# Sample-state stage of the RWKV recurrence: value spreading moved to GpSimd, spread and state update interleaved per head, state stores moved to the following block

A Trainium2 kernel in raw Bass, reviewed for correctness before it was run.

## The reference

~~~python
import math
import jax, jax.numpy as jnp
from jax import lax
import numpy as np
D_MODEL = 1024
BATCH = 1
SEQ = 1024
DEPTH = 1
DEC_BATCH = 8
DEC_SEQ = 8
PAST_LEN = 4096
PAGE_SIZE = 128
A_HEADS = 6
A_HEAD_DIM = 64
A_WIDTH = A_HEADS * A_HEAD_DIM
DECAY_LORA = 64
ICLR_LORA = 64
GATE_LORA = 128
A_COLS = 3 * A_WIDTH + DECAY_LORA + ICLR_LORA + GATE_LORA
B_HEADS = 6
B_NOPE_DIM = 64
B_ROPE_DIM = 32
B_V_DIM = 64
B_WIDTH = B_HEADS * B_V_DIM
KV_RANK = 256
ROPE_BASE = 10000.0
B_COLS = B_HEADS * (B_NOPE_DIM + B_ROPE_DIM) + KV_RANK + B_ROPE_DIM
Q_BLOCK = 128
C_GROUPS = 4
C_GROUP_DIM = 64
C_WIDTH = C_GROUPS * C_GROUP_DIM
POOL_WINDOWS = (2, 4, 8, 16)
POOL_PREFIX = 15
IN_COLS = A_COLS + B_COLS + C_WIDTH
D_FF = 2816
CONV_WIDTH = 3
NORM_EPS = 1e-6
GN_EPS = A_HEAD_DIM * 1e-5
kernel_name = 'hymba_rwkv7_mla_pool_convglu_step'
def rmsnorm(x, g):
    xf = x.astype(jnp.float32)
    y = xf * lax.rsqrt(jnp.mean(xf * xf, axis=-1, keepdims=True) + NORM_EPS)
    return (y * g.astype(jnp.float32)).astype(x.dtype)
def rope_tables(pos):
    inv = ROPE_BASE ** (-jnp.arange(0, B_ROPE_DIM, 2, dtype=jnp.float32) / B_ROPE_DIM)
    ang = pos.astype(jnp.float32)[:, None] * inv[None, :]
    return jnp.cos(ang), jnp.sin(ang)
def apply_rope(x, cos, sin):
    xf = x.astype(jnp.float32)
    h = xf.shape[-1] // 2
    x1, x2 = xf[..., :h], xf[..., h:]
    return jnp.concatenate([x1 * cos - x2 * sin, x1 * sin + x2 * cos], axis=-1).astype(x.dtype)
def rwkv7_mix(pa, shift_prev, wkv_prev, p):
    Bn, T, _ = pa.shape
    prev = jnp.concatenate([shift_prev[:, None].astype(pa.dtype), pa[:, :-1]], axis=1)
    s = (pa + (prev - pa) * p['mu_shift']).astype(jnp.float32)
    o1, o2, o3 = A_WIDTH, 2 * A_WIDTH, 3 * A_WIDTH
    o4 = o3 + DECAY_LORA
    o5 = o4 + ICLR_LORA
    r, k, v = s[..., :o1], s[..., o1:o2], s[..., o2:o3]
    wd, ad, gd = s[..., o3:o4], s[..., o4:o5], s[..., o5:]
    w_log = -jax.nn.softplus(-(p['decay_w0'] + jnp.tanh(wd) @ p['decay_w2'])) - 0.5
    decay = jnp.exp(-jnp.exp(w_log))
    a = jax.nn.sigmoid(p['iclr_a0'] + ad @ p['iclr_a2'])
    g = jax.nn.sigmoid(gd) @ p['gate_g2']
    hd = lambda t: t.reshape(Bn, T, A_HEADS, A_HEAD_DIM)
    kk = hd(k * p['k_k'])
    kk = kk * lax.rsqrt(jnp.maximum(jnp.sum(kk * kk, axis=-1, keepdims=True), 1e-24))
    k = k * (1.0 + (a - 1.0) * p['k_a'])
    rh, kh, vh, wh, ah = hd(r), hd(k), hd(v), hd(decay), hd(a)
    xs = tuple(jnp.moveaxis(t, 1, 0) for t in (rh, wh, kh, vh, -kk, kk * ah))
    def step(S, inp):
        r_t, w_t, k_t, v_t, a_t, b_t = inp
        sa = jnp.einsum('bhij,bhj->bhi', S, a_t)
        S = S * w_t[:, :, None, :] + sa[..., None] * b_t[:, :, None, :] + v_t[..., None] * k_t[:, :, None, :]
        return S, jnp.einsum('bhij,bhj->bhi', S, r_t)
    S_T, ys = lax.scan(step, wkv_prev.astype(jnp.float32), xs)
    y = jnp.moveaxis(ys, 0, 1)
    mu = jnp.mean(y, axis=-1, keepdims=True)
    var = jnp.mean(jnp.square(y - mu), axis=-1, keepdims=True)
    y = ((y - mu) * lax.rsqrt(var + GN_EPS)).reshape(Bn, T, A_WIDTH) * p['lnx_w'] + p['lnx_b']
    bonus = (jnp.sum(rh * kh * p['r_k'], axis=-1, keepdims=True) * vh).reshape(Bn, T, A_WIDTH)
    out = (y + bonus) * g
    return out.astype(pa.dtype), pa[:, -1], S_T
def mla_mix(pb, pos, past, p):
    Bn, T, _ = pb.shape
    qn_end = B_HEADS * B_NOPE_DIM
    qr_end = qn_end + B_HEADS * B_ROPE_DIM
    c_end = qr_end + KV_RANK
    q_nope = pb[..., :qn_end].reshape(Bn, T, B_HEADS, B_NOPE_DIM)
    q_rope = pb[..., qn_end:qr_end].reshape(Bn, T, B_HEADS, B_ROPE_DIM)
    ckv = rmsnorm(pb[..., qr_end:c_end], p['kv_norm_g'])
    cos, sin = rope_tables(pos)
    q_rope = apply_rope(q_rope, cos[:, None], sin[:, None])
    kr = apply_rope(pb[..., c_end:], cos, sin)
    q_lat = jnp.einsum('bthd,chd->bthc', q_nope, p['w_uk'])
    scale = (B_NOPE_DIM + B_ROPE_DIM) ** -0.5
    f32 = jnp.float32
    if past is None:
        nb = T // Q_BLOCK
        blocks = lambda t: jnp.moveaxis(t.reshape((Bn, nb, Q_BLOCK) + t.shape[2:]), 1, 0)
        def attend(blk):
            ql, qr, qp = blk
            sc = (jnp.einsum('bqhc,bkc->bhqk', ql, ckv, preferred_element_type=f32)
                  + jnp.einsum('bqhr,bkr->bhqk', qr, kr, preferred_element_type=f32)) * scale
            sc = jnp.where(pos[None, :] <= qp[:, None], sc, -jnp.inf)
            pr = jax.nn.softmax(sc, axis=-1)
            return jnp.einsum('bhqk,bkc->bqhc', pr, ckv.astype(f32))
        o = lax.map(attend, (blocks(q_lat), blocks(q_rope), pos.reshape(nb, Q_BLOCK)))
        o_lat = jnp.moveaxis(o, 0, 1).reshape(Bn, T, B_HEADS, KV_RANK)
    else:
        ckv_past, kr_past = past
        L = ckv_past.shape[1]
        s_past = (jnp.einsum('bqhc,blc->bhql', q_lat, ckv_past, preferred_element_type=f32)
                  + jnp.einsum('bqhr,blr->bhql', q_rope, kr_past, preferred_element_type=f32)) * scale
        s_new = (jnp.einsum('bqhc,bkc->bhqk', q_lat, ckv, preferred_element_type=f32)
                 + jnp.einsum('bqhr,bkr->bhqk', q_rope, kr, preferred_element_type=f32)) * scale
        s_new = jnp.where(pos[None, :] <= pos[:, None], s_new, -jnp.inf)
        pr = jax.nn.softmax(jnp.concatenate([s_past, s_new], axis=-1), axis=-1)
        o_lat = (jnp.einsum('bhql,blc->bqhc', pr[..., :L], ckv_past.astype(f32))
                 + jnp.einsum('bhqk,bkc->bqhc', pr[..., L:], ckv.astype(f32)))
    out = jnp.einsum('bthc,chd->bthd', o_lat, p['w_uv']).reshape(Bn, T, B_WIDTH)
    return out.astype(pb.dtype), ckv, kr
def pool_mix(pc, pool_prev, pos, p):
    Bn, T, _ = pc.shape
    u = jnp.concatenate([pool_prev.astype(pc.dtype), pc], axis=1)
    uf = u.astype(jnp.float32)
    cs = jnp.concatenate([jnp.zeros((Bn, 1, C_WIDTH), jnp.float32), jnp.cumsum(uf, axis=1)], axis=1)
    end = cs[:, POOL_PREFIX + 1:]
    groups = []
    for gi, w in enumerate(POOL_WINDOWS):
        sl = slice(gi * C_GROUP_DIM, (gi + 1) * C_GROUP_DIM)
        start = cs[:, POOL_PREFIX + 1 - w:POOL_PREFIX + 1 - w + T, sl]
        cnt = jnp.minimum(pos + 1, w).astype(jnp.float32)[None, :, None]
        groups.append((end[..., sl] - start) / cnt - uf[:, POOL_PREFIX:, sl])
    d = jnp.stack(groups, axis=2)
    y = jnp.einsum('btgc,gcd->btgd', d, p['pool_w']).reshape(Bn, T, C_WIDTH) * p['pool_scale']
    return y.astype(pc.dtype), u[:, -POOL_PREFIX:]
def conv_ffn(xn, conv_prev, p):
    Bn, T, _ = xn.shape
    h = xn @ p['w_up']
    up, gate = h[..., :D_FF], h[..., D_FF:]
    gx = jnp.concatenate([conv_prev.astype(h.dtype), gate], axis=1)
    gc = p['conv_b'] + p['conv_w'][0] * gx[:, 0:T]
    for j in range(1, CONV_WIDTH):
        gc = gc + p['conv_w'][j] * gx[:, j:j + T]
    hh = jax.nn.silu(gc) * up
    return hh @ p['w_down'], gx[:, T:]
def decoder_layer(x, pos, shift_prev, wkv_prev, pool_prev, conv_prev, mla_past, p):
    xn = rmsnorm(x, p['g_mix'])
    proj = xn @ p['w_in']
    pa = proj[..., :A_COLS]
    pb = proj[..., A_COLS:A_COLS + B_COLS]
    pc = proj[..., A_COLS + B_COLS:]
    ya, shift_new, wkv_new = rwkv7_mix(pa, shift_prev, wkv_prev, p)
    yb, ckv_new, kr_new = mla_mix(pb, pos, mla_past, p)
    yc, pool_new = pool_mix(pc, pool_prev, pos, p)
    x = x + jnp.concatenate([ya, yb, yc], axis=-1) @ p['w_out']
    yf, conv_new = conv_ffn(rmsnorm(x, p['g_ffn']), conv_prev, p)
    x = x + yf
    return x, (ckv_new, kr_new, wkv_new, shift_new, pool_new, conv_new)
def stack_layers(outs, i):
    return jnp.stack([o[i] for o in outs], axis=0)
def setup_inputs(seed: int = 0) -> dict:
    key = jax.random.key(seed)
    ks = jax.random.split(key, 40)
    f32 = jnp.float32
    nrm = lambda k, shape, sc: jax.random.normal(k, shape, f32) * sc
    n_pages = PAST_LEN // PAGE_SIZE
    n_pool = (DEC_BATCH * n_pages * 5) // 4
    page_table = jax.random.permutation(ks[4], n_pool)[:DEC_BATCH * n_pages].reshape(DEC_BATCH, n_pages).astype(jnp.int32)
    return {
        'x_prompt': nrm(ks[0], (BATCH, SEQ, D_MODEL), 1.0),
        'x_sample': nrm(ks[1], (DEC_BATCH, DEC_SEQ, D_MODEL), 1.0),
        'cache_kv_latent': nrm(ks[2], (DEPTH, n_pool, PAGE_SIZE, KV_RANK), 1.0),
        'cache_k_rope': nrm(ks[3], (DEPTH, n_pool, PAGE_SIZE, B_ROPE_DIM), 1.0),
        'page_table': page_table,
        'state_wkv': nrm(ks[5], (DEPTH, DEC_BATCH, A_HEADS, A_HEAD_DIM, A_HEAD_DIM), 0.5),
        'state_shift': nrm(ks[6], (DEPTH, DEC_BATCH, A_COLS), 1.0),
        'state_pool': nrm(ks[7], (DEPTH, DEC_BATCH, POOL_PREFIX, C_WIDTH), 1.0),
        'state_conv': nrm(ks[8], (DEPTH, DEC_BATCH, CONV_WIDTH - 1, D_FF), 1.0),
        'norm_mix_g': 1.0 + nrm(ks[9], (DEPTH, D_MODEL), 0.05),
        'w_in': nrm(ks[10], (DEPTH, D_MODEL, IN_COLS), D_MODEL ** -0.5),
        'mu_shift': jax.random.uniform(ks[11], (DEPTH, A_COLS), f32),
        'decay_w0': -2.0 + nrm(ks[12], (DEPTH, A_WIDTH), 0.5),
        'decay_w2': nrm(ks[13], (DEPTH, DECAY_LORA, A_WIDTH), DECAY_LORA ** -0.5),
        'iclr_a0': nrm(ks[14], (DEPTH, A_WIDTH), 0.1),
        'iclr_a2': nrm(ks[15], (DEPTH, ICLR_LORA, A_WIDTH), ICLR_LORA ** -0.5),
        'gate_g2': nrm(ks[16], (DEPTH, GATE_LORA, A_WIDTH), GATE_LORA ** -0.5),
        'k_k': 0.85 + nrm(ks[17], (DEPTH, A_WIDTH), 0.05),
        'k_a': 1.0 + nrm(ks[18], (DEPTH, A_WIDTH), 0.05),
        'r_k': nrm(ks[19], (DEPTH, A_HEADS, A_HEAD_DIM), 0.1),
        'lnx_w': 1.0 + nrm(ks[20], (DEPTH, A_WIDTH), 0.05),
        'lnx_b': nrm(ks[21], (DEPTH, A_WIDTH), 0.02),
        'kv_norm_g': 1.0 + nrm(ks[22], (DEPTH, KV_RANK), 0.05),
        'w_uk': nrm(ks[23], (DEPTH, KV_RANK, B_HEADS, B_NOPE_DIM), KV_RANK ** -0.5),
        'w_uv': nrm(ks[24], (DEPTH, KV_RANK, B_HEADS, B_V_DIM), KV_RANK ** -0.5),
        'pool_w': nrm(ks[25], (DEPTH, C_GROUPS, C_GROUP_DIM, C_GROUP_DIM), C_GROUP_DIM ** -0.5),
        'pool_scale': 1.0 + nrm(ks[26], (DEPTH, C_WIDTH), 0.1),
        'w_out': nrm(ks[27], (DEPTH, D_MODEL, D_MODEL), D_MODEL ** -0.5),
        'norm_ffn_g': 1.0 + nrm(ks[28], (DEPTH, D_MODEL), 0.05),
        'w_up': nrm(ks[29], (DEPTH, D_MODEL, 2 * D_FF), D_MODEL ** -0.5),
        'conv_w': nrm(ks[30], (DEPTH, CONV_WIDTH, D_FF), CONV_WIDTH ** -0.5),
        'conv_b': nrm(ks[31], (DEPTH, D_FF), 0.02),
        'w_down': nrm(ks[32], (DEPTH, D_FF, D_MODEL), D_FF ** -0.5),
        'norm_final_g': 1.0 + nrm(ks[33], (D_MODEL,), 0.05),
    }
def reference(x_prompt, x_sample, cache_kv_latent, cache_k_rope, page_table, state_wkv, state_shift,
              state_pool, state_conv, norm_mix_g, w_in, mu_shift, decay_w0, decay_w2, iclr_a0, iclr_a2,
              gate_g2, k_k, k_a, r_k, lnx_w, lnx_b, kv_norm_g, w_uk, w_uv, pool_w, pool_scale, w_out,
              norm_ffn_g, w_up, conv_w, conv_b, w_down, norm_final_g):
    Bp, Tp, _ = x_prompt.shape
    Bs, Ts, _ = x_sample.shape
    past_len = page_table.shape[1] * PAGE_SIZE
    pos_p = jnp.arange(Tp, dtype=jnp.int32)
    pos_s = past_len + jnp.arange(Ts, dtype=jnp.int32)
    dt = x_prompt.dtype
    zero_shift = jnp.zeros((Bp, A_COLS), dt)
    zero_wkv = jnp.zeros((Bp, A_HEADS, A_HEAD_DIM, A_HEAD_DIM), jnp.float32)
    zero_pool = jnp.zeros((Bp, POOL_PREFIX, C_WIDTH), dt)
    zero_conv = jnp.zeros((Bp, CONV_WIDTH - 1, D_FF), dt)
    xp, xs = x_prompt, x_sample
    outs_p, outs_s = [], []
    for l in range(DEPTH):
        p = dict(g_mix=norm_mix_g[l], w_in=w_in[l], mu_shift=mu_shift[l], decay_w0=decay_w0[l],
                 decay_w2=decay_w2[l], iclr_a0=iclr_a0[l], iclr_a2=iclr_a2[l], gate_g2=gate_g2[l],
                 k_k=k_k[l], k_a=k_a[l], r_k=r_k[l], lnx_w=lnx_w[l], lnx_b=lnx_b[l],
                 kv_norm_g=kv_norm_g[l], w_uk=w_uk[l], w_uv=w_uv[l], pool_w=pool_w[l],
                 pool_scale=pool_scale[l], w_out=w_out[l], g_ffn=norm_ffn_g[l], w_up=w_up[l],
                 conv_w=conv_w[l], conv_b=conv_b[l], w_down=w_down[l])
        xp, st_p = decoder_layer(xp, pos_p, zero_shift, zero_wkv, zero_pool, zero_conv, None, p)
        ckv_past = cache_kv_latent[l][page_table].reshape(Bs, past_len, KV_RANK)
        kr_past = cache_k_rope[l][page_table].reshape(Bs, past_len, B_ROPE_DIM)
        xs, st_s = decoder_layer(xs, pos_s, state_shift[l], state_wkv[l], state_pool[l], state_conv[l],
                                 (ckv_past, kr_past), p)
        outs_p.append(st_p)
        outs_s.append(st_s)
    y_prompt = rmsnorm(xp, norm_final_g)
    y_sample = rmsnorm(xs, norm_final_g)
    return (y_prompt, y_sample,
            stack_layers(outs_p, 0), stack_layers(outs_p, 1), stack_layers(outs_p, 2),
            stack_layers(outs_p, 3), stack_layers(outs_p, 4), stack_layers(outs_p, 5),
            stack_layers(outs_s, 0), stack_layers(outs_s, 1), stack_layers(outs_s, 2),
            stack_layers(outs_s, 3), stack_layers(outs_s, 4), stack_layers(outs_s, 5))
_drawn_inputs = setup_inputs
def setup_inputs(seed=0):
    import zlib
    import numpy as np
    out = dict(_drawn_inputs(seed))
    spreads = {}
    factors = {'cache_kv_latent': 3.638,
     'cache_k_rope': 6.767,
     'k_k': 3.243,
     'lnx_w': 3.591,
     'lnx_b': 8.0,
     'conv_b': 6.088}
    for name, (base, spread) in spreads.items():
        noise = np.random.default_rng([zlib.crc32(name.encode()), seed]).standard_normal(out[name].shape)
        drawn = base * np.exp(spread * noise) if base else spread * noise
        out[name] = __import__('jax').numpy.asarray(drawn.astype(out[name].dtype))
    for name, factor in factors.items():
        out[name] = (out[name] * factor).astype(out[name].dtype)
    return out
~~~

## The kernel before

This version passed the check below.

Parts that the change does not touch are left out, as marked.

~~~python
from contextlib import ExitStack
import numpy as np
import concourse.bass as bass
from concourse import mybir
ALU = mybir.AluOpType
ACT = mybir.ActivationFunctionType
AX_X = mybir.AxisListType.X
F32 = mybir.dt.float32
F32R = mybir.dt.float32r
I32 = mybir.dt.int32
P = 128
D = 1024
KD = D // P
SEQ = 1024
NB = 8
TS = 8
NS = NB * TS
T = SEQ + NS
TT = (T + P - 1) // P
TPAD = TT * P
NPAGE = 32
PAGE = 128
NPOOL = 320
H = 6
HD = 64
AW = H * HD
A_COLS = 3 * AW + 256
A_TILES = A_COLS // P
RANK = 256
ROPE = 32
CW = 256
PRE = 15
DFF = 2816
FT = DFF // P
EPS = 1e-6
GN_EPS = HD * 1e-5
SCALE = float(HD + ROPE) ** -0.5
CHUNK = 64
DECAY = -float(np.exp(-0.5))
CH = [(0, 384), (384, 384), (768, 320)]
NEG = -1e30
OUT_SHAPES = [(1, SEQ, D), (NB, TS, D), (1, 1, SEQ, RANK), (1, 1, SEQ, ROPE), (1, 1, H, HD, HD), (1, 1, A_COLS),
              (1, 1, PRE, CW), (1, 1, 2, DFF), (1, NB, TS, RANK), (1, NB, TS, ROPE), (1, NB, H, HD, HD),
              (1, NB, A_COLS), (1, NB, PRE, CW), (1, NB, 2, DFF)]
VEC = {}
# ... lines 46 to 48 left out
NVEC = sum(n for _, n in VEC.values())
CONST = {}
# ... lines 51 to 54 left out
NCONST = sum(n for _, n in CONST.values())
def constants():
# ... lines 57 to 85 left out
    pos = np.concatenate([np.arange(SEQ), NPAGE * PAGE + np.tile(np.arange(TS), NB)]).astype(f)
    inv = (f(10000.0) ** (-np.arange(0, ROPE, 2, dtype=f) / f(ROPE))).astype(f)
    ang = (pos[:, None] * inv[None]).astype(f)
    rope = np.stack([np.tile(np.cos(ang).T, (8, 1)), np.tile(np.sin(ang).T, (8, 1))], 1).astype(f)
# ... lines 90 to 103 left out
def build(nc, I, outs, upto="all"):
# ... lines 105 to 107 left out
    with ctx:
        def sb(name, words, dt=F32, parts=P):
            return ctx.enter_context(nc.sbuf_tensor(name, [parts, words], dt))
        stage_sems = []
        def sem(name):
            stage_sems.append(nc.alloc_semaphore(name))
            return stage_sems[-1]
        YR = 6
        s_po, s_wo, s_co = (nc.alloc_semaphore(n) for n in ("pool_shift_out", "states_out", "history_out"))
        s_nat = [nc.alloc_semaphore(f"rows_out{i}") for i in range(2)]
        s_y = [nc.alloc_semaphore(f"final_out{i}") for i in range(YR)]
        s_xo = [nc.alloc_semaphore(f"x_spilled{i}") for i in range(3)]
        w_in_sem, s_w, s_wu = ([nc.alloc_semaphore(f"{n}{i}") for i in range(k)]
# ... lines 121 to 125 left out
        PS = [ctx.enter_context(nc.psum_tensor(f"bank{i}", [P, 512], F32)) for i in range(8)]
        R0 = 0
        RA = R0 + KD * T
        RS = RA + KD * T
        RC = RS + A_TILES * TPAD
        RW = RC + (NCONST + 7) // 8 * 8
        RM = RW + 4 * KD * P
        RK_ = RM + 1632
        WORK = 15296
# ... lines 135 to 149 left out
        spill = nc.dram_tensor("residual_spill", (P, KD, T), F32, kind="Internal").ap()
# ... lines 151 to 196 left out
        XR = A_TILES * TPAD - 3 * D
# ... lines 198 to 200 left out
        STATES_AT = 4
        cw = Carve()
        XS = 4
# ... lines 204 to 371 left out
        A, B = A_COLS, A_COLS + 864
# ... lines 373 to 382 left out
        LW = PRE + SEQ + NB * (PRE + TS)
        PW = 1 + SEQ + NB * (TS + 1)
# ... lines 385 to 573 left out
        with nc.Block() as block:
            @block.sync
            def _(sp):
# ... lines 577 to 591 left out
                for i in range(TT):
                    n = rows_of(i)
                    sp.wait_ge(n_cp, i + 1)
                    if i < TT - 1:
                        sp.dma_start(kv_p[0, 0, i * P:(i + 1) * P, :], nat[:, i % 2, 0:256]).then_inc(s_nat[i % 2], 16)
                        sp.dma_start(kr_p[0, 0, i * P:(i + 1) * P, :], nat[:, i % 2, 256:]).then_inc(s_nat[i % 2], 16)
                    else:
                        sp.dma_start(kv_s[0].rearrange("b t c -> (b t) c"), nat[0:n, i % 2, 0:256]).then_inc(s_nat[i % 2], 16)
                        sp.dma_start(kr_s[0].rearrange("b t c -> (b t) c"), nat[0:n, i % 2, 256:]).then_inc(s_nat[i % 2], 16)
                sp.wait_ge(s_po, 80)
            @block.scalar
# ... lines 603 to 639 left out
            def _(dve):
# ... lines 641 to 659 left out
                for i in range(TT):
                    n = rows_of(i)
                    dve.wait_ge(n_t, i + 1)
                    if i >= 2:
                        dve.wait_ge(s_nat[i % 2], 32 * (i // 2))
                    dve.tensor_copy(nat[0:n, i % 2, :], PS[6 + i % 2][0:n, 0:288]).then_inc(n_cp, 1)
                    if i == TT - 1:
                        dve.tensor_copy(ckv_new, PS[6 + i % 2][0:n, 0:RANK]).then_inc(n_cp, 1)
# ... lines 668 to 723 left out
        NX = NB // 2
        NG = NPAGE // 4
        NPT = NG + 1
        NL = 5
        EARLY = 2
# ... lines 729 to 736 left out
        s_pg, s_nm = nc.alloc_semaphore("page_table_in"), nc.alloc_semaphore("tables_in")
        s_k = [[nc.alloc_semaphore(f"rows_in{f}{i}") for i in range(NL)] for f in range(2)]
        s_kx = [nc.alloc_semaphore(f"rope_rows_in{i}") for i in range(NL)]
# ... lines 740 to 768 left out
        NQ = len(pairs)
# ... lines 770 to 818 left out
        with nc.Block() as block:
            @block.sync
            def _(sp):
                sp.dma_start(pages[0:1, :], I["page_table"].rearrange("b n -> (b n)").unsqueeze(0)).then_inc(s_pg, 16)
                for m in range(3):
                    if m >= 2:
# ... lines 825 to 856 left out
            def _(pe):
# ... lines 858 to 863 left out
                def keys(m):
                    take(("keys", m))
                    for half, b in enumerate(banks_of["keys", m]):
                        for k in range(2):
                            for f in range(2):
                                h = 2 * m + f
                                last = pe.matmul(PS[b][HD * f:HD * f + HD, :], w_uk[:, k, h * HD:(h + 1) * HD],
                                                 ckv[:, k, 512 * half:512 * half + 512], start=(k == 0),
                                                 stop=(k == 1), skip_group_check=True)
                        last.then_inc(keys_mm, 1)
                def scores(it):
# ... lines 875 to 882 left out
                    j = 2 * (m % 2) + f
                    for half, b in enumerate(banks_of["item", it]):
                        n = min(512, w - 512 * half)
                        last = pe.matmul(PS[b][:, 0:n], qcat[j][head_rows(f), i * P:(i + 1) * P],
                                         kcat[j][head_rows(f), 512 * half:512 * half + n], start=True, stop=True)
                    last.then_inc(sc_mm, 1)
                def turn(u):
# ... lines 890 to 935 left out
            def _(dve):
# ... lines 937 to 958 left out
                def recips(q):
                    two = slice(2 * q, 2 * q + 2)
                    dve.wait_ge(p_exp, 2 * q + 2)
                    src = stat_a[:, 2, two]
# ... lines 963 to 992 left out
            def _(act):
                def copy_keys(m):
                    for half, b in enumerate(banks_of["keys", m]):
                        act.wait_ge(keys_mm, 2 * m + half + 1)
                        for f in range(2):
                            rows = slice(HD * f, HD * f + HD)
                            nc.scalar.copy(kcat[2 * (m % 2) + f][rows, 512 * half:512 * half + 512],
                                           PS[b][rows, :]).then_inc(keys_cp, 1)
                def weights(it):
# ... lines 1002 to 1027 left out
        QN = NX * P
# ... lines 1029 to 1100 left out
        NSTEP = len(steps)
# ... lines 1102 to 1111 left out
        with nc.Block() as block:
# ... lines 1113 to 1125 left out
            def _(pe):
# ... lines 1127 to 1140 left out
                def dscores(s):
                    x, g = steps[s]
                    bank = PS[3 + s % 2]
                    if s >= 2:
                        pe.wait_ge(dp_exp, s - 1)
                    q = [(slice(HD * f, HD * f + HD), slice(x * P + HD * f, x * P + HD * f + HD)) for f in range(2)]
                    if g < NG:
                        j = x * NG + g
# ... lines 1149 to 1177 left out
                def dvalues(s, part_of):
# ... lines 1179 to 1184 left out
                    if g < NG:
                        j = x * NG + g
                        for r in (2 * part_of, 2 * part_of + 1):
                            for f in range(2):
                                rows = kslot[2 * (j % NL) + f]
                                last = pe.matmul(bank[HD * f:HD * f + HD, 0:RANK],
                                                 prT[:, s % 2, r * P + HD * f:r * P + HD * f + HD],
                                                 rows[:, r * RANK:(r + 1) * RANK], start=(r == 0), stop=(r == 3),
                                                 skip_group_check=True)
                    elif part_of == 1:
                        last = pe.matmul(bank[:, 0:RANK], prT[0:NS, s % 2, 0:P], ckv_new, start=True, stop=True)
                    if part_of == 1:
# ... lines 1197 to 1208 left out
                for s in range(NSTEP):
# ... lines 1210 to 1222 left out
                    if s >= 1:
                        dvalues(s - 1, 1)
                for half in range(2):
                    dvalues(NSTEP - 1, half)
                turn_joined(NX - 1)
                pe.wait_ge(j_cp, NX)
# ... lines 1229 to 1237 left out
            def _(dve):
# ... lines 1239 to 1298 left out
                for s in range(NSTEP):
                    x, g = steps[s]
                    following = s + 1 < NSTEP and steps[s + 1][1] < NG and steps[s + 1]
                    softmax_max(s)
                    for half in range(2):
                        if following:
                            copy_keys(following[0] * NG + following[1], half)
                    copy_weights(s)
                    if s >= 1:
# ... lines 1308 to 1368 left out
        AR = cw.take(3 * TT * 2 * P).rearrange("p (m i w t) -> p m i w t", m=3, i=TT, w=2)
# ... lines 1370 to 1391 left out
        with nc.Block() as block:
# ... lines 1393 to 1437 left out
            def _(pe):
# ... lines 1439 to 1448 left out
                def gates(m):
                    for w in range(2):
                        rows = slice(64 * w, 64 * w + 64)
                        for c, (t0, n) in enumerate(tch):
                            if m >= 1:
# ... lines 1454 to 1458 left out
                for m in range(3):
                    for c, (t0, n) in enumerate(tch):
                        u = 6 * m + c
                        if u >= 2:
                            pe.wait_ge(b_cp, u - 1)
                        rows = slice(32 * c, 32 * c + 32)
                        pe.matmul(PS[6 + u % 2][:, 0:n], heads_in[rows, m, 32:], norms[rows, 0:n], start=True,
                                  stop=True).then_inc(b_mm, 1)
# ... lines 1467 to 1548 left out
        def buf(h, b, i=0):
            if i % 2 and b < 2:
                return odd[:, h, b]
            return hb[:, h, b] if h < 5 else hb5[:, b]
        def nat(i, src, cols):
            assert cols.start // P == (cols.stop - 1) // P
            m, o = cols.start // P, cols.start % P
            return sT[:, src + m, i * P + o:i * P + o + cols.stop - cols.start]
        NQ, MP, XX, ND, PA, PB = range(6)
        NPT_ = TT - 1
        SOLVE = ["NQ", "MP", "NT", "MV", "P2", "T2", "P4", "T4", "P8", "T8", "AP", "ZT", "H1", "H2", "H3"]
        SOLVE_S = ["NQ", "MP", "NT", "MV", "P2", "T2", "P4", "T4", "AP"]
        ON_DVE = {"NQ", "MP", "NT", "T2", "T4", "T8", "H1", "H2", "H3", "RT", "GH", "CH"}
        def sequence(i):
            ops = [(i, "nat", j) for j in range(4)]
            late = [(i - 1, "CH", 0), (i - 1, "CH", 1)] + [(i - 1, "Y", m) for m in range(3)]
            if not 0 < i < NPT_:
# ... lines 1566 to 1580 left out
        def by_dve(n):
            _, what, h = all_ops[n]
            return what in ON_DVE or (what == "nat" and h == 0)
        dve_before, act_before = [0], [0]
        for n in range(len(all_ops)):
            dve_before.append(dve_before[-1] + by_dve(n))
            act_before.append(act_before[-1] + (not by_dve(n)))
        rw_mm, rw_dve, rw_act, rw_diag, rw_tinv, rw_lone, rw_uby, s_s0 = (
            sem("rw_product"), sem("rw_taken_dve"), sem("rw_taken_act"), sem("rw_diagonal_blocks"),
            sem("rw_inverse_started"), sem("rw_lone_heads"), sem("rw_u_by_chunk"), sem("rw_zeroed"))
# ... lines 1591 to 1595 left out
        def head(h):
            return slice(64 * (h % 2), 64 * (h % 2) + 64), h // 2
        def masks(i):
            return "_p" if i < NPT_ else "_s"
# ... lines 1600 to 1606 left out
        def product_of(pe, i, what, h, b):
            if what == "nat":
                for m in range(3):
                    x = AR[:, m, i, 0] if h == 0 else sT[:, 3 * (h - 1) + m, i * P:(i + 1) * P]
                    last = pe.transpose(b[:, m * P:(m + 1) * P], x, ident)
                return last
            two = [(slice(HD * f, HD * f + HD), 2 * h + f) for f in range(2)]
            if what == "RT":
                for rows, k in two:
# ... lines 1616 to 1619 left out
            if what == "GH":
                pe.wait_ge(rw_uby, H * i + 2 * h + 2)
                two = [(rows, slice(k * HD, (k + 1) * HD), k) for rows, k in two]
                for rows, cols, k in two:
                    pe.matmul(b[rows, 0:P].rearrange("p (c v) -> p c v", c=2), buf(k, XX)[:, 0:HD],
                              b_by[:, :, cols], start=True, stop=False, skip_group_check=True)
                for rows, cols, k in two:
                    pe.matmul(b[rows, P:2 * P], nat(i, 0, cols), u_by[:, k].rearrange("p c v -> p (c v)"),
                              start=False, stop=False, skip_group_check=True)
                for rows, cols, k in two:
                    last = pe.matmul(b[rows, P:2 * P].rearrange("p (c v) -> p c v", c=2), nat(i, 3, cols),
                                     v_by[:, :, cols], start=False, stop=True, skip_group_check=True)
                return last
            if what == "CH":
                taken(pe, op(i, "GH", 2))
                if h:
                    taken(pe, op(i, "CH", 0))
                elif i:
                    taken(pe, op(i - 1, "CH", 1))
                else:
# ... lines 1640 to 1645 left out
            if what == "Y":
# ... lines 1647 to 1651 left out
                for rows, k in two:
                    pe.matmul(b[rows, 0:P], nat(i, 6, slice(k * HD, (k + 1) * HD)), buf(k, MP, i)[:, P:],
                              start=False, stop=False, skip_group_check=True)
                for c in range(2):
# ... lines 1656 to 1669 left out
            if what == "MV":
                taken(pe, op(i, "MP", h))
                taken(pe, op(i, "nat", 3))
                return pe.matmul(b[:, 0:P], buf(h, MP, i)[:, 0:P], nat(i, 6, slice(m * P, (m + 1) * P)), start=True,
                                 stop=True)
            if what in ("P2", "P4"):
# ... lines 1676 to 1684 left out
            if what in ("T2", "T4", "T8"):
                taken(pe, op(i, "P" + what[1], h))
                if what == "T2":
                    pe.wait_ge(rw_tinv, H * i + h + 1)
                else:
                    taken(pe, op(i, {"T4": "T2", "T8": "T4"}[what], h))
                w = buf(h, {"T2": PA, "T4": PB, "T8": ND}[what])[:, 0:P]
                return pe.matmul(b[:, 0:P], w, tinv[:, h], start=True, stop=True)
            if what == "AP":
                taken(pe, op(i, "T8" if i < NPT_ else "T4", h))
                taken(pe, op(i, "MV", h))
                taken(pe, op(i, "nat", 0))
                return pe.matmul(b[:, 0:P], tinv[:, h], x[:, 0:P], start=True, stop=True)
            if what == "ZT":
# ... lines 1699 to 1704 left out
        def take_dve(dve, turn):
            mk = masks(turn)
            for i, what, h in sequence(turn):
# ... lines 1708 to 1711 left out
                dve.wait_ge(rw_mm, n + 1)
                if what == "nat":
                    for k in range(H):
                        ins = dve.tensor_copy(buf(k, XX)[:, 0:HD], b[:, k * HD:(k + 1) * HD])
                elif what in ("NQ", "MP"):
                    ins = dve.tensor_tensor(buf(h, NQ if what == "NQ" else MP, i), b[:, 0:256], C("keep" + mk), ALU.mult)
                elif what == "NT":
                    ins = dve.tensor_tensor(buf(h, ND)[:, 0:P], b[:, 0:P], C("diag" + mk), ALU.mult)
                    if i < NPT_:
                        ins = dve.tensor_tensor(buf(h, XX)[:, P:], b[:, 0:P], C("off_p"), ALU.mult)
                elif what in ("T2", "T4", "T8"):
                    ins = dve.tensor_tensor(tinv[:, h], b[:, 0:P], tinv[:, h], ALU.add)
                elif what in ("H1", "H2"):
                    ins = dve.tensor_tensor(buf(h, PA)[:, 0:P], b[:, 0:P], buf(h, XX)[:, 0:P], ALU.add)
                elif what == "H3":
                    ins = dve.tensor_tensor(buf(h, XX)[:, 0:P], b[:, 0:P], buf(h, XX)[:, 0:P], ALU.add)
                elif what == "RT":
                    ins = dve.tensor_tensor(rt_[:, h], b[:, 0:P], AR[:, h, i, 1], ALU.add)
                elif what == "GH":
                    dve.tensor_tensor(gts[:, h], b[:, 0:P].rearrange("p (c v) -> p c v", c=2),
                                      C("eye_pair").rearrange("p (c v) -> p c v", c=2), ALU.add)
# ... lines 1733 to 1742 left out
        def take_act(act, turn):
            def u_by_chunk(i, h):
                taken(act, op(i, "H3", h))
                for c in range(2):
                    tr = slice(HD * c, HD * c + HD)
                    ins = nc.scalar.copy(u_by[tr, h, c], buf(h, XX)[tr, HD:P])
                ins.then_inc(rw_uby, 1)
            for i, what, h in sequence(turn):
# ... lines 1751 to 1754 left out
                act.wait_ge(rw_mm, n + 1)
                if what == "nat":
                    act.wait_ge(rw_lone, 2 * H * (i + 1))
                    ins = nc.scalar.copy(sT[:, 3 * h - 3:3 * h, i * P:(i + 1) * P],
                                         b[:, 0:AW].rearrange("p (m t) -> p m t", m=3))
                    if i < NPT_ and h != 2:
                        for c in range(2):
                            tr = slice(HD * c, HD * c + HD)
                            ins = nc.scalar.copy((b_by if h == 1 else v_by)[tr, c], b[tr, 0:AW])
                elif what == "MV":
                    ins = nc.scalar.copy(buf(h, XX)[:, HD:P], b[:, HD * (h % 2):HD * (h % 2) + HD])
                elif what == "Y":
                    ins = nc.scalar.copy(AR[:, h, i, 0], b[:, 0:P])
                else:
# ... lines 1769 to 1775 left out
        def lone_heads(pool, i):
            for w in range(2):
                for h in range(H):
                    rows, m = head(h)
                    if w + h:
                        pool.wait_ge(rw_lone, 2 * H * i + H * w + h)
                    elif i:
                        pool.wait_ge(rw_tinv, H * i)
                    if i >= 1:
                        pool.wait_ge(rw_mm, op(i - 1, ("NQ", "MP")[w], h) + 1)
                    nc.gpsimd.tensor_copy(lone[rows, w, h], sT[rows, 3 * w + m, i * P:(i + 1) * P]
                                          ).then_inc(rw_lone, 1)
        def diagonals(pool, i):
            pool.wait_ge(rw_lone, 2 * H * (i + 1))
            for h in range(H):
# ... lines 1791 to 1794 left out
                                        ).then_inc(rw_diag, 1)
                pool.wait_ge(rw_diag, H * i + h + 1)
                nc.gpsimd.tensor_tensor(tinv[:, h], buf(h, ND)[:, P:], ident, ALU.add).then_inc(rw_tinv, 1)
        with nc.Block() as block:
            @block.gpsimd
            def _(pool):
                nc.gpsimd.memset(lone, 0.0).then_inc(s_s0, 1)
                nc.gpsimd.memset(states[:, 0], 0.0)
                nc.gpsimd.memset(b_by, 0.0)
                nc.gpsimd.memset(v_by, 0.0)
                nc.gpsimd.memset(u_by, 0.0).then_inc(s_s0, 1)
                pool.wait_ge(s_s0, 2)
                lone_heads(pool, 0)
                for i in range(NPT_):
                    diagonals(pool, i)
                    lone_heads(pool, i + 1)
            @block.tensor
            def _(pe):
                for i in range(NPT_):
                    products(pe, i)
            @block.vector
            def _(dve):
                for i in range(NPT_):
                    take_dve(dve, i)
            @block.scalar
            def _(act):
                act.wait_ge(s_s0, 2)
                for i in range(NPT_):
                    take_act(act, i)
        if upto == "recur":
            return
        i8 = TT - 1
        SL = sT[:, 3:5, 0:768].rearrange("p a (q c) -> p a q c", q=2)
        s0 = [sT[:, m, 0:512] for m in range(3)]
        um = [sT[0:64, 5, 0:512], sT[0:64, 6, 0:512]]
        vm = [sT[0:64, 7, 0:512], sT[0:64, 8, 0:512]]
        spread = [sT[:, 5, 512:896], sT[:, 6, 512:896]]
        hss_out = sT[0:64, 7, 512:896]
        wt, ut = (x.rearrange("p (m t) -> p m t", m=3) for x in spread)
        s_sl, st_t, st_cp, sm_mm, sm_act, sm_dve, sm_vm, s_w1 = (
            sem("states_in2"), sem("states_turned"), sem("statesT_copied"), sem("sample_product"),
            sem("sample_taken_act"), sem("sample_taken_dve"), sem("sample_values_spread"),
            sem("sample_steps"))
        def s_taken(eng, q):
            if q < 18:
                eng.wait_ge(sm_act, q + 1)
            elif q < 30:
                eng.wait_ge(sm_dve, q - 17)
            else:
                eng.wait_ge(sm_act, q - 11)
        with nc.Block() as block:
            @block.sync
            def _(sp):
                for b in range(NB):
                    q, half = divmod(b, 2)
                    sp.dma_start(SL[64 * half:64 * half + 64, q // 2, q % 2].rearrange("p (h j) -> p h j", h=H),
                                 I["state_wkv"][0, b].rearrange("h i j -> i h j")).then_inc(s_sl, 16)
                sp.wait_ge(sm_act, 22)
                for b in range(NB):
                    q, half = divmod(b, 2)
                    sp.dma_start(wkv_s[0, b].rearrange("h i j -> i h j"),
                                 SL[64 * half:64 * half + 64, q // 2, q % 2].rearrange("p (h j) -> p h j", h=H)
                                 ).then_inc(s_wo, 16)
                sp.dma_start(wkv_p[0, 0].rearrange("h i j -> i h j"),
                             hss_out.rearrange("p (h j) -> p h j", h=H)).then_inc(s_wo, 16)
            @block.gpsimd
            def _(pool):
                diagonals(pool, i8)
            @block.tensor
            def _(pe):
                products(pe, i8)
                taken(pe, op(i8, "RT", 2))
                taken(pe, op(i8, "AP", 5))
                pe.wait_ge(s_sl, 128)
                for m in range(3):
                    for q in range(4):
                        last = pe.transpose(PS[m][:, q * P:(q + 1) * P], SL[:, q // 2, q % 2, m * P:(m + 1) * P], ident)
                last.then_inc(st_t, 1)
                pe.wait_ge(st_cp, 3)
                for q in range(34):
                    b = PS[q % 8]
                    if q >= 8:
                        s_taken(pe, q - 8)
                    what, h = divmod(q, 6)
                    if q < 30:
                        rows, m = head(h)
                        x = buf(h, XX)
                        cols = slice(h * HD, (h + 1) * HD)
                    if what == 0:
                        last = pe.matmul(b[rows, 0:NS], x[:, 0:HD], ident[:, 0:NS], start=True, stop=True)
                    elif what == 1:
                        s_taken(pe, h)
                        pe.matmul(b[rows, 0:NS], x[:, HD:P], ident[:, 0:NS], start=True, stop=False,
                                  skip_group_check=True)
                        for s in range(NB):
                            last = pe.matmul(b[rows, TS * s:TS * s + TS], s0[m][rows, s * HD:(s + 1) * HD],
                                             wt[rows, m, TS * s:TS * s + TS], start=False, stop=(s == NB - 1),
                                             skip_group_check=True)
                    elif what == 2:
                        pe.matmul(b[rows, 0:P], x[:, HD:P], buf(h, NQ, i8)[:, P:], start=True, stop=False,
                                  skip_group_check=True)
                        pe.matmul(b[rows, 0:P], nat(i8, 6, cols), buf(h, MP, i8)[:, P:], start=False, stop=False,
                                  skip_group_check=True)
                        for s in range(NB):
                            last = pe.matmul(b[rows, TS * s:TS * s + TS], s0[m][rows, s * HD:(s + 1) * HD],
                                             rt_[rows, m, TS * s:TS * s + TS], start=False, stop=(s == NB - 1),
                                             skip_group_check=True)
                    elif what == 3:
                        s_taken(pe, 6 + h)
                        last = pe.matmul(b[0:NS, 0:HD], ut[rows, m, 0:NS], ident[rows, 64 * (h % 2):64 * (h % 2) + 64],
                                         start=True, stop=True)
                    elif what == 4:
                        s_taken(pe, 18 + h)
                        pe.wait_ge(sm_vm, h + 1)
                        pe.matmul(b[rows, :], nat(i8, 0, cols)[0:NS], um[h % 2], start=True, stop=False)
                        last = pe.matmul(b[rows, :], nat(i8, 3, cols)[0:NS], vm[h % 2], start=False, stop=True)
                    elif q < 33:
                        m = q - 30
                        s_taken(pe, 29)
                        for k in range(4):
                            last = pe.transpose(b[:, k * P:(k + 1) * P], s0[m][:, k * P:(k + 1) * P], ident)
                    else:
                        for m in range(3):
                            last = pe.transpose(b[0:HD, m * P:(m + 1) * P], states[:, nch % 4, m], ident)
                    last.then_inc(sm_mm, 1)
            @block.vector
            def _(dve):
                take_dve(dve, i8)
                dve.wait_ge(st_t, 1)
                for m in range(3):
                    dve.tensor_copy(s0[m], PS[m][:, :]).then_inc(st_cp, 1)
                def expand(h):
                    sel = C("seq_of")[0:NS, :].unsqueeze(2).broadcast_to([NS, NB, HD])
                    cols = slice(h * HD, (h + 1) * HD)
                    if h >= 2:
                        dve.wait_ge(sm_mm, 24 + h - 1)
                    dve.tensor_tensor(vm[h % 2].rearrange("p (b v) -> p b v", b=NB),
                                      nat(i8, 6, cols)[0:NS].unsqueeze(1).broadcast_to([NS, NB, HD]), sel, ALU.mult
                                      ).then_inc(sm_vm, 1)
                    dve.wait_ge(sm_mm, 18 + h + 1)
                    dve.tensor_tensor(um[h % 2].rearrange("p (b v) -> p b v", b=NB),
                                      PS[(18 + h) % 8][0:NS, 0:HD].unsqueeze(1).broadcast_to([NS, NB, HD]), sel,
                                      ALU.mult).then_inc(sm_dve, 1)
                def new_state(h):
                    rows, m = head(h)
                    dve.wait_ge(sm_mm, 24 + h + 1)
                    st = s0[m][rows]
                    dve.tensor_tensor(st, PS[(24 + h) % 8][rows, :], st, ALU.add).then_inc(s_w1, 1)
                    dve.wait_ge(s_w1, h + 1)
                    st = st.rearrange("p (b v) -> p b v", b=NB)
                    dve.tensor_tensor(st, st, dc[rows, m, nch:].unsqueeze(2).broadcast_to([HD, NB, HD]), ALU.mult
                                      ).then_inc(sm_dve, 1)
                for h in range(H):
                    expand(h)
                for h in range(H):
                    new_state(h)
            @block.scalar
            def _(act):
                take_act(act, i8)
                for q in range(18):
                    what, h = divmod(q, 6)
                    rows, m = head(h)
                    act.wait_ge(sm_mm, q + 1)
                    b = PS[q % 8]
                    dst = (wt[rows, m], ut[rows, m], AR[rows, m, i8, 0])[what]
                    w = NS if what < 2 else P
                    nc.scalar.copy(dst[:, 0:w], b[rows, 0:w]).then_inc(sm_act, 1)
                for q in range(30, 34):
                    act.wait_ge(sm_mm, q + 1)
                    b = PS[q % 8]
                    if q < 33:
                        m = q - 30
                        nc.scalar.copy(SL[:, :, :, m * P:(m + 1) * P],
                                       b[:, :].rearrange("p (a q c) -> p a q c", a=2, q=2)).then_inc(sm_act, 1)
                    else:
                        nc.scalar.copy(hss_out, b[0:HD, 0:AW]).then_inc(sm_act, 1)
        if upto == "recur_s":
            return
        new_stage()
        cw = Carve(loop_base)
        ysq = [cw.take(384) for _ in range(2)]
        yout = [cw.take(384) for _ in range(3)]
        devs = cw.take(384)
        heads_in = cw.take(480).rearrange("p (m c) -> p m c", m=3)
        jobs = [(m, c) for m in range(3) for c in range(3)]
        NJ = len(jobs)
        g_sig, y_mean, y_cen, y_sqd, y_var, y_root, y_ri, y_bc, g_mm, y_done, y_nrm, y_aff, y_bon = (
            sem("gate_sigmoid"), sem("y_mean"), sem("y_centred"), sem("y_squared"), sem("y_variance"),
            sem("y_root"), sem("y_recip"), sem("y_recip_spread"), sem("gate_product"), sem("mixed_written"),
            sem("y_normed"), sem("y_scaled_shifted"), sem("bonus_added"))
        w_out = I["w_out"][0].rearrange("(k p) c -> p k c", p=P)
        w_out_raw = [tiled(work[:, KD * T + 2 * T + i * KD * P:][:, 0:KD * P]) for i in range(2)]
        assert cw.at <= KD * T + 2 * T
        s_xr, s_hd = sem("residual_back"), sem("head_sums_in2")
        with nc.Block() as block:
            @block.sync
            def _(sp):
                sp.dma_start(heads_in, I["c_heads"]).then_inc(s_hd, 16)
                for m in range(2):
                    sp.dma_start(w_out_raw[m], w_out[:, :, m * P:(m + 1) * P]).then_inc(s_w[m], 16)
                sp.dma_start(xT, spill).then_inc(s_xr, 16)
                sp.wait_ge(s_xr, 16)
                sp.wait_ge(s_wo, 16 * 9)
            @block.tensor
            def _(pe):
                def mean(j):
                    m, c = jobs[j]
                    if j >= 2:
                        pe.wait_ge(y_cen, j - 1)
                    pe.matmul(PS[j % 2][:, 0:384], C("head_ones"), AR[:, m, 3 * c:3 * c + 3, 0], start=True,
                              stop=True).then_inc(y_mean, 1)
                def gate_product(j):
                    m, c = jobs[j]
                    if j >= 3:
                        pe.wait_ge(y_done, j - 2)
                    pe.matmul(PS[5 + j % 3][:, 0:384], g2[:, m * P:(m + 1) * P], sT[:, 10, 384 * c:384 * (c + 1)],
                              start=True, stop=True).then_inc(g_mm, 1)
                mean(0)
                mean(1)
                pe.wait_ge(s_hd, 16)
                for j, (m, c) in enumerate(jobs):
                    pe.wait_ge(y_sqd, j + 1)
                    pe.matmul(PS[2][32 * c:32 * c + 32, 0:384], heads_in[:, m, 0:32], ysq[j % 2], start=(m == 0),
                              stop=(m == 2), skip_group_check=True).then_inc(y_var, 1)
                    if j + 2 < NJ:
                        mean(j + 2)
                pe.wait_ge(g_sig, 2)
                for j in range(3):
                    gate_product(j)
                pe.wait_ge(y_ri, 1)
                for j, (m, c) in enumerate(jobs):
                    if j >= 2:
                        pe.wait_ge(y_nrm, j - 1)
                    rows = slice(32 * c, 32 * c + 32)
                    pe.matmul(PS[3 + j % 2][:, 0:384], heads_in[rows, m, 32:], devs[rows], start=True, stop=True
                              ).then_inc(y_bc, 1)
                    if 3 <= j:
                        gate_product(j)
# ... lines 2033 to 2087 left out
        LO_NOW = 3
# ... lines 2089 to 2097 left out
        inv_rms = sqb[:, 0:384]
        rms_parts = [(slice(0, 96), slice(0, CH[2][1])), (slice(0, 64), slice(CH[2][1], CH[0][1]))]
        n_sp = sem("res_recip_spread")
        op_mm, op_cp, n_sq, n_acc, n_mm, n_rt, n_ri, n_hi, n_lo = (
# ... lines 2102 to 2212 left out
        GROUPS = [4, 4, 4, 4, 3, 3]
        G = max(GROUPS)
# ... lines 2215 to 2223 left out
        NW = len(stream)
# ... lines 2225 to 2236 left out
        GW = 2 + SEQ + NB * (2 + TS)
# ... lines 2238 to 2254 left out
        with nc.Block() as block:
# ... lines 2256 to 2275 left out
            def _(pe):
                for j, item in enumerate(stream):
# ... lines 2278 to 2281 left out
                    for c, (t0, n) in enumerate(CH):
                        g = 3 * j + c
                        if g >= 8:
                            pj, pc = divmod(g - 8, 3)
                            done = {"gate": f_gate, "up": f_up, "down": f_dn}[stream[pj][0]]
                            pe.wait_ge(done, 3 * order[pj] + pc + 1)
# ... lines 2288 to 2307 left out
            def _(act):
# ... lines 2309 to 2315 left out
                for j, item in enumerate(stream):
                    if item[0] == "gate":
                        gate(j, item[1])
                    elif item[0] == "up":
                        f = item[1]
                        act.wait_ge(f_up, 3 * f + 3)
# ... lines 2322 to 2327 left out
            def _(dve):
# ... lines 2329 to 2379 left out
                for j, item in enumerate(stream):
                    if item[0] == "gate":
                        take_gate(j, item[1])
                        conv(item[1])
                    elif item[0] == "up":
                        inner(j, item[1])
                    else:
# ... lines 2387 to 2492 left out
def kernel(**inputs):
# ... lines 2494 to 2499 left out
    for name, a in {**inputs, **constants()}.items():
        a = _np.ascontiguousarray(a)
        arrays[f"in_{name}_dram"] = a
        args[name] = nc.dram_tensor(f"in_{name}_dram", a.shape, _mybir.dt.from_np(a.dtype), kind="ExternalInput").ap()
    outs = [nc.dram_tensor(f"out_{i}_dram", shape, _mybir.dt.float32, kind="ExternalOutput").ap()
# ... lines 2505 to 2509 left out
~~~

## The change

The change shortens the tail of the recurrence for the decode sequences. GpSimd now builds the per-sequence value operands `vm` while the Vector engine builds `um`, and the Vector engine updates head h-1's state right after it spreads head h. Separate semaphores mark "added" and "new", so a PSUM bank is released after the add and each pair of heads is transposed as soon as it is ready. The stores of the new states are issued at the start of the next block, where they overlap with the normalisation work.

~~~diff
--- before.py
+++ after.py
@@ -1830,17 +1830,20 @@
         vm = [sT[0:64, 7, 0:512], sT[0:64, 8, 0:512]]
         spread = [sT[:, 5, 512:896], sT[:, 6, 512:896]]
         hss_out = sT[0:64, 7, 512:896]
         wt, ut = (x.rearrange("p (m t) -> p m t", m=3) for x in spread)
-        s_sl, st_t, st_cp, sm_mm, sm_act, sm_dve, sm_vm, s_w1 = (
+        s_sl, st_t, st_cp, sm_mm, sm_act, sm_dve, sm_vm, sm_add, sm_new = (
             sem("states_in2"), sem("states_turned"), sem("statesT_copied"), sem("sample_product"),
             sem("sample_taken_act"), sem("sample_taken_dve"), sem("sample_values_spread"),
-            sem("sample_steps"))
+            sem("sample_states_added"), sem("sample_states_new"))
+        of_sequence = C("seq_of")[0:NS, :].unsqueeze(2).broadcast_to([NS, NB, HD])
         def s_taken(eng, q):
             if q < 18:
                 eng.wait_ge(sm_act, q + 1)
+            elif q < 24:
+                eng.wait_ge(sm_dve, q - 17)
             elif q < 30:
-                eng.wait_ge(sm_dve, q - 17)
+                eng.wait_ge(sm_add, q - 23)
             else:
                 eng.wait_ge(sm_act, q - 11)
         with nc.Block() as block:
             @block.sync
@@ -1848,19 +1851,18 @@
                 for b in range(NB):
                     q, half = divmod(b, 2)
                     sp.dma_start(SL[64 * half:64 * half + 64, q // 2, q % 2].rearrange("p (h j) -> p h j", h=H),
                                  I["state_wkv"][0, b].rearrange("h i j -> i h j")).then_inc(s_sl, 16)
-                sp.wait_ge(sm_act, 22)
-                for b in range(NB):
-                    q, half = divmod(b, 2)
-                    sp.dma_start(wkv_s[0, b].rearrange("h i j -> i h j"),
-                                 SL[64 * half:64 * half + 64, q // 2, q % 2].rearrange("p (h j) -> p h j", h=H)
-                                 ).then_inc(s_wo, 16)
-                sp.dma_start(wkv_p[0, 0].rearrange("h i j -> i h j"),
-                             hss_out.rearrange("p (h j) -> p h j", h=H)).then_inc(s_wo, 16)
             @block.gpsimd
             def _(pool):
                 diagonals(pool, i8)
+                pool.wait_ge(rw_tinv, H * TT)
+                for h in range(H):
+                    if h >= 2:
+                        pool.wait_ge(sm_mm, 24 + h - 1)
+                    nc.gpsimd.tensor_tensor(vm[h % 2].rearrange("p (b v) -> p b v", b=NB),
+                                            nat(i8, 6, slice(h * HD, (h + 1) * HD))[0:NS].unsqueeze(1)
+                                            .broadcast_to([NS, NB, HD]), of_sequence, ALU.mult).then_inc(sm_vm, 1)
             @block.tensor
             def _(pe):
                 products(pe, i8)
                 taken(pe, op(i8, "RT", 2))
@@ -1909,9 +1911,9 @@
                         pe.matmul(b[rows, :], nat(i8, 0, cols)[0:NS], um[h % 2], start=True, stop=False)
                         last = pe.matmul(b[rows, :], nat(i8, 3, cols)[0:NS], vm[h % 2], start=False, stop=True)
                     elif q < 33:
                         m = q - 30
-                        s_taken(pe, 29)
+                        pe.wait_ge(sm_new, 2 * (m + 1))
                         for k in range(4):
                             last = pe.transpose(b[:, k * P:(k + 1) * P], s0[m][:, k * P:(k + 1) * P], ident)
                     else:
                         for m in range(3):
@@ -1923,32 +1925,28 @@
                 dve.wait_ge(st_t, 1)
                 for m in range(3):
                     dve.tensor_copy(s0[m], PS[m][:, :]).then_inc(st_cp, 1)
                 def expand(h):
-                    sel = C("seq_of")[0:NS, :].unsqueeze(2).broadcast_to([NS, NB, HD])
-                    cols = slice(h * HD, (h + 1) * HD)
                     if h >= 2:
                         dve.wait_ge(sm_mm, 24 + h - 1)
-                    dve.tensor_tensor(vm[h % 2].rearrange("p (b v) -> p b v", b=NB),
-                                      nat(i8, 6, cols)[0:NS].unsqueeze(1).broadcast_to([NS, NB, HD]), sel, ALU.mult
-                                      ).then_inc(sm_vm, 1)
                     dve.wait_ge(sm_mm, 18 + h + 1)
                     dve.tensor_tensor(um[h % 2].rearrange("p (b v) -> p b v", b=NB),
-                                      PS[(18 + h) % 8][0:NS, 0:HD].unsqueeze(1).broadcast_to([NS, NB, HD]), sel,
-                                      ALU.mult).then_inc(sm_dve, 1)
+                                      PS[(18 + h) % 8][0:NS, 0:HD].unsqueeze(1).broadcast_to([NS, NB, HD]),
+                                      of_sequence, ALU.mult).then_inc(sm_dve, 1)
                 def new_state(h):
                     rows, m = head(h)
                     dve.wait_ge(sm_mm, 24 + h + 1)
                     st = s0[m][rows]
-                    dve.tensor_tensor(st, PS[(24 + h) % 8][rows, :], st, ALU.add).then_inc(s_w1, 1)
-                    dve.wait_ge(s_w1, h + 1)
+                    dve.tensor_tensor(st, PS[(24 + h) % 8][rows, :], st, ALU.add).then_inc(sm_add, 1)
+                    dve.wait_ge(sm_add, h + 1)
                     st = st.rearrange("p (b v) -> p b v", b=NB)
                     dve.tensor_tensor(st, st, dc[rows, m, nch:].unsqueeze(2).broadcast_to([HD, NB, HD]), ALU.mult
-                                      ).then_inc(sm_dve, 1)
-                for h in range(H):
+                                      ).then_inc(sm_new, 1)
+                expand(0)
+                for h in range(1, H):
                     expand(h)
-                for h in range(H):
-                    new_state(h)
+                    new_state(h - 1)
+                new_state(H - 1)
             @block.scalar
             def _(act):
                 take_act(act, i8)
                 for q in range(18):
@@ -1989,8 +1987,15 @@
         with nc.Block() as block:
             @block.sync
             def _(sp):
                 sp.dma_start(heads_in, I["c_heads"]).then_inc(s_hd, 16)
+                for b in range(NB):
+                    q, half = divmod(b, 2)
+                    sp.dma_start(wkv_s[0, b].rearrange("h i j -> i h j"),
+                                 SL[64 * half:64 * half + 64, q // 2, q % 2].rearrange("p (h j) -> p h j", h=H)
+                                 ).then_inc(s_wo, 16)
+                sp.dma_start(wkv_p[0, 0].rearrange("h i j -> i h j"),
+                             hss_out.rearrange("p (h j) -> p h j", h=H)).then_inc(s_wo, 16)
                 for m in range(2):
                     sp.dma_start(w_out_raw[m], w_out[:, :, m * P:(m + 1) * P]).then_inc(s_w[m], 16)
                 sp.dma_start(xT, spill).then_inc(s_xr, 16)
                 sp.wait_ge(s_xr, 16)
~~~

## The check

The check is the build for the chip, then a run in the instruction-level simulator with its race detector on. The run must end, and the outputs must be finite and agree with the reference within bounds. The ways it can end:

A. it passes
B. a data race: two accesses to the same memory (SBUF, PSUM or DRAM) that nothing orders, a PSUM bank conflict among them
C. a semaphore race: a wait that different increments can meet, or an increment or clear that is not ordered with a wait and can change what the wait sees
D. deadlock or hang: instructions wait on each other for ever, whether the build finds the cycle, the simulator stops, or the run times out
E. NaN or inf turns up in an output or on the way
F. wrong values: finite, but they differ from the reference by more than the check allows
G. a read of memory that was never written or still holds another tile's data, or an access out of bounds
H. the build refuses the kernel: no space, an operand or instruction that the hardware rules do not allow, or a check of the builder such as low-precision accumulation
I. the chip stops the program with an error

## The review, before the run

**GpSimd's read of the natural-layout v (least trusted).** `vm` is computed from `nat(i8, 6, ...)`, which is `sT[0:64, 6:9, 1024:1152]`. ScalarE writes that in its `("nat", 3)` copy of turn 8.
- The old Vector code ran after `dve.wait_ge(st_t, 1)`. That wait implied AP, hence MV, hence `taken(pe, op(i, "nat", 3))`.
- GpSimd now has only the waits in `diagonals` and `pool.wait_ge(rw_tinv, H * TT)`. The latter (54) counts GpSimd's own increments and says nothing about ScalarE.
- What remains is indirect: the diagonals need NQ of head 5, and PE must reuse PSUM banks to get there. If products rotate over eight banks, PE must see nat 3 taken before the op eight places later.
- With nat 0..3 followed directly by NQ 0..5, the distance is 6 and the read is unordered. With the five `late` ops in between, or NQ and MP interleaved, it is at least 8 and ordered.
- The order is not shown, but there is a hint. PE reuses `PS[0..2]` after only `RT 2` and `AP 5` are taken, so the late Y ops must precede AP. A slot right after the nat ops fits. This is likely closed, but no visible line proves it.

**vm and um slots.**
- `vm[h % 2]` is rewritten after `sm_mm >= 24 + h - 1`, when product 24+h-2 has finished. `um` has the same guard. PE waits for `sm_vm >= h + 1` and `sm_dve >= h + 1`.
- Columns 0:512 of tiles 7 and 8 overlap neither turn 8's columns, nor `hss_out` (512:896), nor chunk 7's late reads (896:1024).

**Deadlock.**
- Products 18..23 need only ScalarE. Product 24 needs `sm_dve` 1 and `sm_vm` 1, so `new_state(0)` after `expand(1)` can run.
- `expand(2)` needs `sm_mm` 25. Product 28 needs `sm_dve` 5, `sm_vm` 5 and bank 4 back (`sm_dve` 3). `new_state(5)` needs product 29, which needs `sm_dve` 6.
- GpSimd's last wait is 28. There is no cycle.

**Bank reuse.**
- 26..29 take banks 2..5 after `sm_dve` 1..4. 30 and 31 take banks 6 and 7 after `sm_dve` 5 and 6.
- 32 and 33 take banks 0 and 1 after `sm_add` 1 and 2. Only the add reads PSUM, so release at the add is right.

**State in place.** The multiply waits for its own add through `sm_add >= h + 1`. Transpose m waits for `sm_new >= 2 * (m + 1)`, which covers heads 2m and 2m+1. Products 6..17, which read `s0`, finish before `sm_mm` reaches 25.

**Semaphore totals.** `sm_dve`, `sm_add`, `sm_new` and `sm_vm` each end at 6, and each has one incrementing engine. The final `sm_act` value (22) is no longer waited for in the block, so the block's end must order it before any clearing by `new_stage()`.

**Moved stores.**
- They read `SL` and `hss_out`, written by ScalarE in the previous block, without a semaphore. The kernel already relies on that boundary: the `SL` loads overwrite `sT` used in the block before, with no wait on sync.
- The stores were already in flight during the next block, since `s_wo` was only awaited at its end. That block therefore could not overwrite these regions before either.
- `s_wo` is not a stage semaphore, and 8 + 1 stores still meet `16 * 9`.

**Legality and numerics.** GpSimd touches SBUF only, as the Trainium skill's PSUM page requires. The operands are [64, 8, 64] broadcasts starting at partition 0. The arithmetic is the same.

Chances: A 0.56, B 0.33, C 0.04, D 0.02, E 0.01, F 0.01, G 0.01, H 0.02, I 0.00.

Forecast: A

## The result

The version failed with a data race.

~~~text
RaceCondition: Single-core race (core 0)
READ(rwkv_streamsT_51) without proper synchronization with prior op WRITE(rwkv_streamsT_51) which is Activation instruction #987, but this READ is only synchronized with Activation instructions through #985.
Prior Instruction I-20425 : ACT TensorCopy wait:S[rw_lone_heads]>=108 out=[dt.float32@rwkv_streamsT_51_set+7936:[[12672, 128], [1152, 3], [1, 128]]] in=[dt.float32@bank3_set:[[512, 128], [1, 384]]]  update:S[rw_taken_act]++1
Current Instruction I-19821 :  PL TensorTensor wait:S[rw_inverse_started]>=54 out=[dt.float32@rwkv_streamsT_51_set+8064:[[12672, 64], [1, 512]]] in=[dt.float32@rwkv_streamsT_51_set+7936:[[12672, 64], [0, 8], [1, 64]], dt.float32@constants_52_set+1698:[[1708, 64], [1, 8], [0, 64]]] op=AluOpType.mult  update:S[sample_values_spread]++1
~~~

## The repair

A later version passed the same check. Against the failing version:

~~~diff
--- before.py
+++ after.py
@@ -1850,18 +1850,19 @@
             def _(sp):
                 for b in range(NB):
                     q, half = divmod(b, 2)
                     sp.dma_start(SL[64 * half:64 * half + 64, q // 2, q % 2].rearrange("p (h j) -> p h j", h=H),
                                  I["state_wkv"][0, b].rearrange("h i j -> i h j")).then_inc(s_sl, 16)
             @block.gpsimd
             def _(pool):
                 diagonals(pool, i8)
                 pool.wait_ge(rw_tinv, H * TT)
+                taken(pool, op(i8, "nat", 3))
                 for h in range(H):
                     if h >= 2:
                         pool.wait_ge(sm_mm, 24 + h - 1)
                     nc.gpsimd.tensor_tensor(vm[h % 2].rearrange("p (b v) -> p b v", b=NB),
                                             nat(i8, 6, slice(h * HD, (h + 1) * HD))[0:NS].unsqueeze(1)
                                             .broadcast_to([NS, NB, HD]), of_sequence, ALU.mult).then_inc(sm_vm, 1)
             @block.tensor
             def _(pe):
                 products(pe, i8)
~~~

## Why

**The fault.** The change moved the `vm` multiply from the Vector engine to GpSimd. The order that had protected its input stayed behind.

GpSimd now runs `diagonals(pool, i8)`, then `pool.wait_ge(rw_tinv, H * TT)`, and then reads `nat(i8, 6, ...)`. None of the printed waits between there and the first read concerns the ScalarE copy that produces this data.

**Matching the message.**
- `TT` is 9, so `i8` is 8. `H * TT` is 54, which is the reader's `S[rw_inverse_started]>=54`. The adds in `diagonals` increment that semaphore on GpSimd itself.
- The writer waits for `S[rw_lone_heads]>=108`, which is `2 * H * (i + 1)` with i = 8. So it is a `"nat"` copy of turn 8.
- A tile of `sT` has 1152 columns, and 6 * 1152 + 8 * 128 = 7936. That is the start of `sT[:, 3 * h - 3:3 * h, ...]` with h = 3, hence `op(i8, "nat", 3)`.
- The reader's input also starts at 7936. Its output starts at 8064 = 7 * 1152, which is `vm[0]`. Offset 7936 is also column 0 of head 0, so this is the trip h = 0.

The tool says that the read is ordered with ScalarE only through #985, while the writer is #987. Whatever indirect order the diagonals carry, it stops short of the copy.

**What ordered it before.** The Vector engine first waited for `st_t`. PE increments that after `products(pe, i8)`, in which the MV product waits on `taken(pe, op(i, "nat", 3))`. ScalarE, PE and Vector thus formed one chain.

**Which trips were exposed.** Trips 0 and 1 have no further wait. From h = 2 the wait `sm_mm >= 24 + h - 1` asks for at least 25. PE reaches that only after `products(pe, i8)`, so those trips inherit the order through PE. The tool stopped at trip 0, and the exposure of trip 1 is read from the code.

**The repair.** One line does it: `taken(pool, op(i8, "nat", 3))` before the loop. The body of `taken` is left out above. `by_dve` gives nat 3 to ScalarE, and the message shows the copy ending with `S[rw_taken_act]++1`, so the call must wait on that count.

This is a real cure, since the reader waits on the increment carried by the producing instruction. One wait covers all six heads, because that single copy writes tiles 6, 7 and 8.

**What has nothing to do with it.** The split into `sm_add` and `sm_new`, the interleaving of `expand` with `new_state`, and the stores moved to the next block are unchanged in the version that passes. `pool.wait_ge(rw_tinv, H * TT)` stays too.

**Not settled.** The body of `sequence` for turn 8 and the inner waits of `diagonals` are left out, so why the indirect order ends at #985 cannot be traced. Nor is it shown whether the simulated read returned old or new data.

## On a chip

It could do harm on a chip. The Trainium skill's page "Trainium Architecture — The Big Picture" says that engines run in parallel and synchronise only through semaphores, and by the code nat 3 turns `sT` tiles 6 to 8 over in place, so an early read would take v in the untransposed layout: finite values and wrong new states. Whether GpSimd would ever be that early, with six diagonals to do first, is not run.

## The review in hindsight

The review put this read first, as "least trusted", and named the cause: 54 "counts GpSimd's own increments and says nothing about ScalarE". It nevertheless chose A.

The step that went wrong is "A slot right after the nat ops fits. This is likely closed, but no visible line proves it." An order was assumed from a guessed position of the `late` operations and a guessed reuse of banks.

Three printed places spoke against resting on that guess:
- `if not 0 < i < NPT_:` is true for i = 8 (as for i = 0), so turn 8 takes a branch that turns 1 to 7 do not take. Its body is left out, so no printed line places the late operations in turn 8.
- ScalarE's nat copy waits for `rw_lone` at `2 * H * (i + 1)`, and `diagonals` opens with the same wait. Both engines wait for the same count, with nothing printed that puts the copy first.
- The one other reader of nat 3 that the review traced, the old Vector code, is ordered after it through `taken(pe, op(i, "nat", 3))`. The new reader has no counterpart.

The rest of the review, on slots, banks, counts and moved stores, agrees with the repaired version passing unchanged there.

## What to carry to other kernels

When an operation moves to another engine, list each of its inputs and find, for the new engine, the wait that orders it after the producer; the old engine's waits do not come along. A wait on a semaphore that only the same engine increments adds no order after another engine's writes beyond what the waiting engine's earlier waits already gave. Check the first trips of a loop apart from the later ones, since a slot-reuse wait that begins at the third trip can order the later reads and leave the first two open. Where an order rests only on indirect bank reuse, add a wait on the producing instruction's own increment, and keep the waits that guard the banks.
